# A change to a kernel

A Trainium2 kernel in Tile for eight cores. Each change is traced through the code before it is run; then its result is given, and at the end why.

## The inputs

From the reference program:

~~~python
D_MODEL = 1024
BATCH = 1
SEQ = 256
DEPTH = 2
GRID_W = 64
CTX_LEN = 256
HEAD_DIM = 64
ROPE_THETA = 10000.0
EPS = 1e-6
N_SUB = 3
N_MOD = 3 * N_SUB
D_FF = 2816
S5_WIDTH = D_MODEL // 2
S5_GROUP = 16
S5_GROUPS = S5_WIDTH // S5_GROUP
S5_STATE = 64
S5_MIN_STEP = 1e-3
S5_MAX_STEP = 1e-1
GA_HEADS = (D_MODEL // 2) // HEAD_DIM
GA_KV = GA_HEADS // 4
AB_IN = S5_WIDTH + (GA_HEADS + 2 * GA_KV) * HEAD_DIM
Q_BLOCK = 128
WIN_HEADS = D_MODEL // HEAD_DIM
WIN_KV = WIN_HEADS // 4
WINDOW = 128
WIN_BLOCK = 128
WIN_IN = (WIN_HEADS + 2 * WIN_KV) * HEAD_DIM
N_EVEN = (DEPTH + 1) // 2
N_ODD = DEPTH // 2
kernel_name = 'hybrid_s5_gqa_swa_macaron_dit'
_drawn_inputs = setup_float32
def setup_float32(seed: int = 0) -> dict:
    key = jax.random.key(0)
    ks = iter(jax.random.split(key, 32))
    f32 = jnp.float32
    def nrm(shape, scale):
        return scale * jax.random.normal(next(ks), shape, f32)
    d = D_MODEL
    g, p, hh = S5_GROUPS, S5_STATE, S5_GROUP
    return {
        'x': nrm((BATCH, SEQ, d), 1.0),
        'c': nrm((BATCH, d), 1.0),
        'ctx': nrm((BATCH, CTX_LEN, d), 1.0),
        'c_ctx': nrm((d,), 1.0),
        'mod_w': nrm((DEPTH, d, N_MOD * d), 0.5 * d ** -0.5),
        'mod_b': nrm((DEPTH, N_MOD * d), 0.01),
        'norm_g': 1.0 + nrm((DEPTH, N_SUB, d), 0.02),
        'ffn_wg': nrm((DEPTH, 2, d, D_FF), d ** -0.5),
        'ffn_wu': nrm((DEPTH, 2, d, D_FF), d ** -0.5),
        'ffn_wd': nrm((DEPTH, 2, D_FF, d), D_FF ** -0.5),
        'w_out': nrm((DEPTH, d, d), d ** -0.5),
        'qk_norm': 1.0 + nrm((DEPTH, 2, HEAD_DIM), 0.02),
        'ab_w_in': nrm((N_EVEN, d, AB_IN), d ** -0.5),
        's5_lam_re': -0.5 + nrm((N_EVEN, 2, g, p), 0.01),
        's5_lam_im': jnp.pi * jnp.arange(p, dtype=f32) + nrm((N_EVEN, 2, g, p), 0.01),
        's5_b_re': nrm((N_EVEN, 2, g, p, hh), (2 * hh) ** -0.5),
        's5_b_im': nrm((N_EVEN, 2, g, p, hh), (2 * hh) ** -0.5),
        's5_c_re': nrm((N_EVEN, 2, g, hh, p), p ** -0.5),
        's5_c_im': nrm((N_EVEN, 2, g, hh, p), p ** -0.5),
        's5_log_step': jax.random.uniform(next(ks), (N_EVEN, 2, g), f32,
                                          math.log(S5_MIN_STEP), math.log(S5_MAX_STEP)),
        's5_d': nrm((N_EVEN, S5_WIDTH), 1.0),
        's5_glu_w': nrm((N_EVEN, 2, S5_WIDTH, S5_WIDTH), S5_WIDTH ** -0.5),
        'win_w_in': nrm((N_ODD, d, WIN_IN), d ** -0.5),
        'win_sink': nrm((N_ODD, WIN_HEADS), 0.5),
    }
def setup_float32(seed=0):
    import zlib
    import numpy as np
    out = dict(_drawn_inputs(seed))
    spreads = {}
    factors = {'mod_b': 5.682,
     'norm_g': 8.0,
     'qk_norm': 8.0,
     's5_lam_re': 64.0,
     's5_lam_im': 37.736,
     's5_b_re': 51.808,
     's5_b_im': 53.976,
     's5_c_re': 53.112,
     's5_c_im': 55.536,
     's5_log_step': 42.336,
     'win_sink': 8.0}
    for name, (base, spread) in spreads.items():
        noise = np.random.default_rng([zlib.crc32(name.encode()), seed]).standard_normal(out[name].shape)
        drawn = base * np.exp(spread * noise) if base else spread * noise
        out[name] = jnp.asarray(drawn.astype(out[name].dtype))
    for name, factor in factors.items():
        out[name] = (out[name] * factor).astype(out[name].dtype)
    return out
def setup_inputs():
    return {k: jnp.asarray(v).astype(jnp.bfloat16) for k, v in setup_float32(0).items()}
~~~

## The kernel

This version passes the check below. Parts that the changes do not touch are left out, as marked.

~~~python
import math
import numpy as np
import ml_dtypes
from concourse import mybir
import concourse.bass as bass
AF = mybir.ActivationFunctionType
ALU = mybir.AluOpType
AX = mybir.AxisListType
BF = mybir.dt.bfloat16
F16 = mybir.dt.float16
F32 = mybir.dt.float32
I32 = mybir.dt.int32
PSUM = bass.MemoryType.PSUM
CORES = ("core_a", "core_b", "hbm")
GROUP = [list(range(8))]
EPS = 1e-6
CH = ((0, 128), (128, 128), (256, 96))
def input_shard_spec():
    return {
        "x": (None, CORES, None),
        "ctx": (None, CORES, None),
        "c": (None, CORES),
# ... lines 23 to 37 left out
def rope_tables():
    inv = 10000.0 ** (-np.arange(16, dtype=np.float32) / 16)
    n = np.arange(256)
    r, col = (n // 64).astype(np.float32), (n % 64).astype(np.float32)
    ang = np.concatenate([r[:, None] * inv, col[:, None] * inv], -1)
    cos, sin = np.cos(ang), np.sin(ang)
    c2 = np.concatenate([cos, cos], -1).reshape(2, 128, 64).transpose(1, 0, 2)
    s2 = np.concatenate([-sin, sin], -1).reshape(2, 128, 64).transpose(1, 0, 2)
    return np.ascontiguousarray(np.concatenate([c2, s2], 1).astype(np.float32))
class K:
    def __init__(self, tc, ins, outs):
        self.tc, self.nc, self.ins, self.out = tc, tc.nc, ins, outs[0]
        self.n = 0
    def nm(self, p):
        self.n += 1
        return f"{p}_{self.n}"
    def t(self, pool, shape, dtype, tag):
        return pool.tile(shape, dtype, tag=tag, name=self.nm(tag))
    def constants(self):
        nc, P = self.nc, self.cst
        kk = np.arange(128)
        m0 = np.where(kk[None, :] <= kk[:, None], 0.0, -1e30)
# ... lines 60 to 62 left out
        self.cb = P.tile([128, 384], BF, name="cb")
        self.idb = self.cb[:, 0:128]
        self.mask = self.cb[:, 128:384].rearrange("p (i k) -> p i k", i=2)
        self.id16 = P.tile([128, 128], F16, name="id16")
        self.ones = P.tile([128, 128], BF, name="ones")
        self.warm = P.tile([128, 1], F32, name="warm")
# ... lines 69 to 77 left out
        self.cf = P.tile([128, 320], F32, name="cf")
# ... lines 79 to 88 left out
        self.ch = P.tile([128, 1856], F16, name="ch")
        self.selI = self.ch[0:64, 0:960].rearrange("p (g c) -> p g c", g=4)
        self.selO = self.ch[:, 960:1856].rearrange("p (t c) -> p t c", t=8)
    def load_first(self):
        nc, P, ins = self.nc, self.cst, self.ins
        self.xin = self.t(self.hTp, [64, 1024], BF, "hk")
        self.cin = P.tile([128, 2], BF, name="cin")
        self.mbn = P.tile([72, 2, 128], BF, name="mbn")
        self.ngn = P.tile([48, 128], BF, name="ngn")
# ... lines 98 to 105 left out
    def load_small(self):
        nc, P, ins = self.nc, self.cst, self.ins
        self.lamn = P.tile([8, 2, 64], BF, name="lamn")
        self.lsn = P.tile([4, 2], BF, name="lsn")
        self.bn = P.tile([128, 2, 4, 16], BF, name="bn")
        self.cn = P.tile([64, 2, 2, 64], BF, name="cn")
        self.dB = P.tile([128, 64], BF, name="dB")
        self.qkb = P.tile([128, 2, 128], BF, name="qkb")
        self.sinkb = P.tile([128, 2], BF, name="sinkb")
        yield self.lsn[:], ins["s5_log_step"][0].rearrange("d g -> g d")
        yield self.lamn[0:4], ins["s5_lam_re"][0].rearrange("d g p -> g d p")
        yield self.lamn[4:8], ins["s5_lam_im"][0].rearrange("d g p -> g d p")
        yield self.cf[:], self.cf_d[:, :]
        for r, n in enumerate(("s5_c_re", "s5_c_im")):
            yield self.cn[:, r], ins[n][0].rearrange("d g h p -> (g h) d p")
        for r, n in enumerate(("s5_b_re", "s5_b_im")):
            for d in range(2):
                yield self.bn[d * 64:d * 64 + 64, r], ins[n][0, d].rearrange("g p h -> p g h")
        yield self.dB[:], ins["s5_d"].rearrange("o p -> (o p)").partition_broadcast(128)
        yield self.qkb[:].rearrange("p a b -> p (a b)"), ins["qk_norm"].rearrange("l a b -> (l a b)").partition_broadcast(128)
        yield self.sinkb[:], ins["win_sink"].rearrange("o h -> (o h)").partition_broadcast(128)
        yield self.ch[:], self.ch_d[:, :]
    def load_mod(self, l, j0, j1, step=12):
        for j in range(j0, j1, step):
            c = slice(j * 128, (j + step) * 128)
            yield self.modw[l][:, c], self.ins["mod_w"][l][:, c]
    def load_ffn(self, l, i):
        ins = self.ins
        wg = self.t(self.wff, [128, 8, 352], BF, "wg")
        wu = self.t(self.wff, [128, 8, 352], BF, "wu")
        wd = self.t(self.wff, [128, 3, 1024], BF, "wd")
        self.ff[l, i] = (wg, wu, wd)
        for w, n in ((wg, "ffn_wg"), (wu, "ffn_wu")):
            for k in (0, 4):
                yield w[:, k:k + 4], ins[n][l, i].rearrange("(k p) f -> p k f", p=128)[:, k:k + 4]
        for c, (o, n) in enumerate(CH):
            yield wd[0:n, c, :], ins["ffn_wd"][l, i][o:o + n]
    def load_mix(self, l):
        ins, pid = self.ins, self.pid
        w = self.t(self.wmx, [128, 8, 256], BF, "win")
        self.win[l] = w
        src = (ins["ab_w_in"] if l == 0 else ins["win_w_in"])[0]
        if l == 0:
            cols = ((0, 64, pid * 64), (64, 64, pid * 64 + 512), (128, 64, (pid // 4) * 64 + 1024), (192, 64, (pid // 4) * 64 + 1152))
        else:
            cols = ((0, 128, pid * 128), (128, 64, (pid // 2) * 64 + 1024), (192, 64, (pid // 2) * 64 + 1280))
        for o, m, st in cols:
            yield w[:, :, o:o + m], src[:, bass.ds(st, m)].rearrange("(k p) n -> p k n", p=128)
    def perm(self, src, c):
        return src.rearrange("(R c l) n -> c R l n", R=8, c=4)[c]
    def load_wout(self, l):
        w = self.t(self.wmx, [128, 8, 1024], BF, "wout")
        src = self.ins["w_out"][l]
        self.wout[l] = w
        n = 8 if l == 1 else 4
        for c in range(0, 8 - n):
            yield w[:, 4 + c, :], self.perm(src[512:1024], c)
        for k in range(0, n, 2):
            yield w[:, k:k + 2, :], src.rearrange("(k p) n -> p k n", p=128)[:, k:k + 2]
    def load_glu(self):
        w = self.wmx.tile([128, 2, 4, 512], BF, name="wglu")
        self.glu = w
        for z in range(2):
            for c in range(4):
                yield w[:, z, c, :], self.perm(self.ins["s5_glu_w"][0, z], c)
    def silu_c(self):
        nc, P = self.nc, self.cst
        t = P.tile([128, 2], F32, name="ct")
        a = P.tile([128, 2], F32, name="ca")
        self.cs = P.tile([128, 2], F16, name="cs")
        nc.scalar.activation(t[:], self.cin[:], AF.Tanh, scale=0.5)
        nc.vector.tensor_scalar(out=a[:], in0=t[:], scalar1=0.5, scalar2=0.5, op0=ALU.mult, op1=ALU.add)
        nc.vector.tensor_tensor(out=self.cs[:], in0=a[:], in1=self.cin[:], op=ALU.mult)
    def params(self):
        nc, P = self.nc, self.cst
        self.mbT = P.tile([128, 2, 72], F32, name="mbT")
        self.ngT = P.tile([128, 48], F32, name="ngT")
        ps = self.t(self.ps_mx, [128, 1024], BF, "mx")
        for l in range(2):
            nc.tensor.transpose(ps[:, l * 72:l * 72 + 72], self.mbn[:, l, :], self.idb[0:72, 0:72])
        nc.tensor.transpose(ps[:, 144:192], self.ngn[:], self.idb[0:48, 0:48])
        nc.vector.tensor_copy(self.mbT[:].rearrange("p l j -> p (l j)"), ps[:, 0:144])
        nc.vector.tensor_copy(self.ngT[:], ps[:, 144:192])
    def rope_params(self):
        nc, P = self.nc, self.cst
        V = nc.vector
        self.rA = P.tile([128, 2, 2, 2, 64], F32, name="rA")
        self.rB = P.tile([128, 2, 2, 2, 64], F32, name="rB")
        self.qkg = P.tile([128, 2, 2, 64], F32, name="qkg")
        self.sinkf = P.tile([128, 2], F32, name="sinkf")
        self.nsink = P.tile([128, 2], F32, name="nsink")
        V.tensor_copy(self.sinkf[:], self.sinkb[:])
        V.tensor_scalar(out=self.nsink[:], in0=self.sinkb[:], scalar1=-1.0, scalar2=None, op0=ALU.mult)
        q = self.qkb[:].rearrange("p l (a d) -> p l a d", a=2)
        V.tensor_scalar(out=self.qkg[:, :, 0], in0=q[:, :, 0], scalar1=0.125, scalar2=None, op0=ALU.mult)
        V.tensor_copy(self.qkg[:, :, 1], q[:, :, 1])
        yield 0, 0.1, 0, 9
        for l in range(2):
            for a in range(2):
                g = self.qkg[:, l, a]
                gs = g.rearrange("p (h j) -> p h j", h=2)
                nc.gpsimd.tensor_tensor(out=self.rA[:, l, a], in0=self.rope[:, 0:2, :],
                                in1=g.unsqueeze(1).to_broadcast([128, 2, 64]), op=ALU.mult)
                for h in range(2):
                    nc.gpsimd.tensor_tensor(out=self.rB[:, l, a, :, h * 32:h * 32 + 32],
                                    in0=self.rope[:, 2:4, h * 32:h * 32 + 32],
                                    in1=gs[:, 1 - h:2 - h, :].to_broadcast([128, 2, 32]), op=ALU.mult)
                yield 0, 0.1, 0, 9
    def mods(self, l, j0, j1):
        nc, tc = self.nc, self.tc
        nj = j1 - j0
        part = self.cst.tile([128, nj * 2], F32, name=self.nm("mpart"))
        for jb in range(j0, j1, 24):
# ... lines 219 to 222 left out
            if jb + 24 < j1:
                yield 0.9, 0, 0.3
        allp = self.t(self.tmp, [128, 1152], F32, "mall")[:, 0:nj * 16].rearrange("p (r j) -> p r j", r=8)
        with tc.collective(replica_groups=GROUP, shared_outs=[allp], sems=1, stream="mod") as cc:
            inc = cc.remote_dma_broadcast_einops(allp, part[:], remote_sem=cc.sems[0], repeat="R p k -> S p R k")
# ... lines 228 to 232 left out
        for i in range(3):
# ... lines 234 to 236 left out
            for s in (1, 0):
                G = self.cst.tile([128, 8], F32, name=f"G{l}{i}{s}")
                nc.vector.scalar_tensor_tensor(out=G[:], in0=m[:, b + 8:b + 16, s], scalar=1.0,
                                               in1=self.ngT[:, (l * 3 + i) * 8:(l * 3 + i) * 8 + 8], op0=ALU.add, op1=ALU.mult)
                gt = self.cst.tile([128, 8], F32, name=f"gt{l}{i}{s}")
                nc.vector.tensor_scalar(out=gt[:], in0=m[:, b + 16:b + 24, s], scalar1=16.0 if i != 1 else 1.0, scalar2=None, op0=ALU.mult)
                self.G[l, i, s], self.gt[l, i, s] = G, gt
        yield 0, 1.0, 0
    def init_x(self):
        nc = self.nc
        ps = self.t(self.ps_mx, [128, 1024], BF, "mx")
        for k in range(8):
            nc.tensor.transpose(ps[:, k * 64:k * 64 + 64], self.xin[:, k * 128:(k + 1) * 128], self.idb[0:64, 0:64])
        v = ps[:, 0:512].rearrange("p (k s t) -> p s k t", k=8, s=2)
        for s in (1, 0):
            nc.vector.tensor_copy(self.X[s][:], v[:, s])
    def newton(self, y, w, shape):
        nc = self.nc
        t = self.t(self.tmp, shape, F32, "nw_t%d" % shape[1])
        nc.vector.tensor_scalar(out=y[:].bitcast(I32), in0=w[:].bitcast(I32), scalar1=-0.5, scalar2=519526879.0, op0=ALU.mult, op1=ALU.add)
        for _ in range(2):
            nc.vector.tensor_tensor(out=t[:], in0=y[:], in1=y[:], op=ALU.mult)
            nc.vector.tensor_tensor(out=t[:], in0=t[:], in1=w[:], op=ALU.mult)
            nc.vector.scalar_tensor_tensor(out=y[:], in0=t[:], scalar=1.5, in1=y[:], op0=ALU.add, op1=ALU.mult)
    def norm_stat(self, s):
        nc = self.nc
        X = self.X[s]
        sq = self.t(self.tmp, [128, 8, 32], BF, f"sq{s}")
        nc.scalar.activation(sq[:], X[:], AF.Square)
        return sq
    def norm_rs(self, s, sq):
        nc = self.nc
        ps = self.t(self.ps_sm, [128, 512], F32, "sm")
        for k in range(8):
            nc.tensor.matmul(ps[:, 0:32], lhsT=self.ones[:], rhs=sq[:, k, :], start=(k == 0), stop=(k == 7))
        w = self.t(self.tmp, [128, 32], F32, f"nw_w{s}")
        y = self.t(self.tmp, [128, 32], F32, f"nw_y{s}")
        nc.vector.tensor_scalar(out=w[:], in0=ps[:, 0:32], scalar1=-0.5, scalar2=-0.5 * EPS, op0=ALU.mult, op1=ALU.add)
        self.newton(y, w, [128, 32])
        return y
    def times(self, out, x, y, axis):
        self.nc.vector.tensor_tensor(out=out, in0=x, in1=y.unsqueeze(axis).to_broadcast([128, 8, 32]), op=ALU.mult)
    def norm_send(self, s, l, i, xg):
        nc, tc = self.nc, self.tc
        h = self.t(self.tmp, [128, 8, 32], F16, f"h{s}")
        nc.vector.tensor_tensor(out=h[:], in0=xg[:], in1=self.modT[l][:, i * 24:i * 24 + 8, s].unsqueeze(2).to_broadcast([128, 8, 32]), op=ALU.add)
        hT = self.t(self.hTp, [128, 8, 8, 32], F16, f"hT{s}")
        with tc.collective(replica_groups=GROUP, shared_outs=[hT[:]], sems=1, stream=f"s{s}") as cc:
            inc = cc.remote_dma_broadcast_einops(hT[:], h[:], remote_sem=cc.sems[0], repeat="R p k t -> S p R k t")
            cc.wait_inc(cc.sems[0], inc, acquire=[hT[:]])
        self.hT[s] = hT
    def norm(self, s, l, i):
        sq = self.norm_stat(s)
        yield from self.wait(self.ev["mods", l, i])
        xg = self.t(self.tmp, [128, 8, 32], F32, f"xg{s}")
        self.times(xg[:], self.X[s][:], self.G[l, i, s][:], 2)
        yield 0, 0.35, 0.3
        y = self.norm_rs(s, sq)
        self.times(xg[:], xg[:], y[:], 1)
        self.norm_send(s, l, i, xg)
        yield 0.25, 2.0, 2.6, 6 - s
    def ffn(self, s, l, i):
        nc, tc = self.nc, self.tc
        yield from self.wait(self.ev["ffw", l, i // 2])
        hT = self.hT[s]
        wg, wu, wd = self.ff[l, i // 2]
# ... lines 303 to 315 left out
        src = self.t(self.rsp, [128, 8, 8, 32], F16, f"rs{s}")
        yield from self.wait(self.ev["mods", l, i])
        gt = self.gt[l, i, s]
        for mp in range(4):
# ... lines 320 to 342 left out
        X = self.X[s][:].rearrange("p k t -> p (k t)")
        nc.vector.tensor_tensor(out=X, in0=X, in1=ps[:, 0:256], op=ALU.add)
        yield 1.05, 0.35, 0.1
    def qk_norm(self, s, l, z, nq, nk, rope):
        nc = self.nc
        V = nc.vector
        nh = nq + nk
        tl = lambda dt, n: self.t(self.tmp, [128, 2, 3, 64], dt, f"{n}{s}")[:, :, 0:nh]
        sq = tl(F32, "qsq")
# ... lines 352 to 380 left out
    def proj_nat(self, s, l, hT, c0, n):
        nc = self.nc
        hk = self.t(self.hTp, [128, 8, 256], F16, "hk")
        nc.vector.tensor_copy(hk[:].rearrange("p k (R t) -> p k R t", R=8), hT[:].rearrange("p R k t -> p k R t"))
        ps = self.t(self.ps_mx, [128, 2, 256], F32, "mx")
        for i in range(2):
            for k in range(8):
                nc.tensor.matmul(ps[:, i, 0:n], lhsT=hk[:, k, i * 128:(i + 1) * 128], rhs=self.win[l][:, k, c0:c0 + n], start=(k == 0), stop=(k == 7))
        return ps
# ... lines 390 to 408 left out
    def p_transpose(self, s, dst, nt):
        nc = self.nc
        psp = self.t(self.ps_mx, [128, 8, 128], F16, "mx")
        for j in range(nt):
            nc.tensor.transpose(psp[:, j], self.p[s][:, j * 128:(j + 1) * 128], self.id16[:])
        nc.scalar.activation(dst, psp[:, 0:nt], AF.Copy)
    def mixer_ab(self, s):
# ... lines 416 to 418 left out
        for k in range(8):
            nc.tensor.matmul(psu[0:64, 0:256], lhsT=w[:, k, 0:64], rhs=hT[:, :, k, :], start=(k == 0), stop=(k == 7))
        u = self.t(self.tmp, [64, 256], F16, f"s5u{s}")
        nc.scalar.activation(u[:], psu[0:64, 0:256], AF.Copy)
        msrc = self.t(self.mxp, [128, 8, 32], F16, f"ms{s}")
        yield 1.05, 0, -0.5
        ps = self.proj_nat(s, 0, hT, 64, 192)
        z = self.t(self.tmp, [128, 2, 2, 64], F32, f"zwl{s}")
        nc.scalar.activation(z[:].rearrange("p i h d -> p i (h d)"), ps[:, :, 0:128], AF.Copy)
        base = 0 if s == 1 else 2
        nc.scalar.activation(self.v0[:, base:base + 2, 64:128], ps[:, :, 128:192], AF.Copy)
        yield 1.6, 0, 0
        ev = self.event("half", s)
        self.spawn(self.attention(s, z, msrc), ev)
        yield from self.s5(s, u, msrc)
        yield from self.wait(ev)
        cat = self.t(self.mxp, [128, 8, 32], F16, f"cat{s}")
        with tc.collective(replica_groups=GROUP, shared_outs=[cat[:]], sems=1, stream=f"s{s}") as cc:
# ... lines 437 to 440 left out
    def attention(self, s, z, msrc):
        nc = self.nc
        base = 0 if s == 1 else 2
        yield from self.qk_norm(s, 0, z[:], 1, 1, s == 0)
        o = self.qo[s]
        pst = self.t(self.ps_mx, [128, 1024], F16, "mx")
        for a in (1, 0):
            for i in range(2):
                nc.tensor.transpose(pst[0:64, (a * 2 + i) * 128:(a * 2 + i + 1) * 128], o[:, i, a, :], self.id16[:])
        qT = self.t(self.tmp, [64, 256], F16, f"qT{s}")
        nc.scalar.activation(self.k0[:, base * 128:base * 128 + 256], pst[0:64, 256:512], AF.Copy)
        nc.scalar.activation(qT[:], pst[0:64, 0:256], AF.Copy)
        yield 0.4, 0, 0.6
        if s == 1:
            self.event("kv").set()
        else:
            yield from self.wait(self.event("kv"))
        nk = 256 if s == 1 else 512
        nt = nk // 128
        pT = self.t(self.tmp, [128, 4, 256], F16, f"pT{s}")
        for i in range(2):
            pss = self.t(self.ps_mx, [128, 512], F32, "mx")
# ... lines 463 to 467 left out
        for j in range(nt):
            nc.tensor.matmul(pso[:, 0:256], lhsT=self.v0[:, j, :], rhs=pT[:, j], start=(j == 0), stop=(j == nt - 1))
        nc.scalar.activation(msrc[64:128].rearrange("p S t -> p (S t)"), pso[64:128, 0:256], AF.Copy)
        yield 0.5, 0, 0.4
    def reduce_angle(self, r, ang, k):
        V = self.nc.vector
        M = 12582912.0
        hi = 6.28125
        lo = 2 * math.pi - hi
        V.tensor_scalar(out=k, in0=ang, scalar1=1 / (2 * math.pi), scalar2=M, op0=ALU.mult, op1=ALU.add)
        V.tensor_scalar(out=k, in0=k, scalar1=M, scalar2=None, op0=ALU.subtract)
        V.scalar_tensor_tensor(out=r, in0=k, scalar=-hi, in1=ang, op0=ALU.mult, op1=ALU.add)
        V.scalar_tensor_tensor(out=r, in0=k, scalar=-lo, in1=r, op0=ALU.mult, op1=ALU.add)
        V.tensor_scalar(out=r, in0=r, scalar1=3.1415925, scalar2=-3.1415925, op0=ALU.min, op1=ALU.max)
    def cmul(self, outr, outi, ar, ai, br, bi, t1, t2, eng=None, neg=False):
        E = eng or self.nc.vector
        E.tensor_tensor(out=t1, in0=ar, in1=br, op=ALU.mult)
        E.tensor_tensor(out=t2, in0=ai, in1=bi, op=ALU.mult)
        E.tensor_tensor(out=outr, in0=t1, in1=t2, op=ALU.subtract)
        E.tensor_tensor(out=t1, in0=ar, in1=bi, op=ALU.mult)
        E.tensor_tensor(out=t2, in0=ai, in1=br, op=ALU.mult)
        if neg:
            E.tensor_scalar(out=t1, in0=t1, scalar1=-1.0, scalar2=None, op0=ALU.mult)
        E.tensor_tensor(out=outi, in0=t1, in1=t2, op=ALU.subtract if neg else ALU.add)
    def s5_setup(self):
        nc, P, T = self.nc, self.cst, self.tmp
        V, Q = nc.vector, nc.gpsimd
        f = lambda n, w: T.tile([128, w], F32, name="s5_" + n, tag="s5_" + n)[:]
        self.H = [P.tile([128, 2, 4, 32], F16, name=f"s5H{s}") for s in range(2)]
        Q.memset(self.H[1][:], 0.0)
        self.car = P.tile([128, 2, 4], F32, name="s5car")
        CLp = self.t(self.hTp, [128, 2, 4, 240], F16, "hk")
        Q.memset(CLp[:], 0.0)
        ls8 = T.tile([4, 2, 64], BF, name="ls8", tag="ls8")
        V.tensor_copy(ls8[:], self.lsn[:].unsqueeze(2).to_broadcast([4, 2, 64]))
        ps = self.t(self.ps_mx, [128, 1024], BF, "mx")
        nc.tensor.transpose(ps[:, 0:8], self.lamn[:].rearrange("g d p -> g (d p)"), self.idb[0:8, 0:8])
        nc.tensor.transpose(ps[:, 8:12], ls8[:].rearrange("g d p -> g (d p)"), self.idb[0:4, 0:4])
        for r in range(2):
            nc.tensor.transpose(ps[:, 64 + r * 64:128 + r * 64], self.cn[:, r].rearrange("q d p -> q (d p)"), self.idb[0:64, 0:64])
        re, im, dt = f("re", 4), f("im", 4), f("dt", 4)
        nc.scalar.activation(dt, ps[:, 8:12], AF.Exp)
        V.tensor_scalar(out=re, in0=ps[:, 0:4], scalar1=-1e-4, scalar2=None, op0=ALU.min)
        V.tensor_copy(im, ps[:, 4:8])
        C = T.tile([128, 2, 4, 16], F32, name="s5C", tag="s5C")
        V.tensor_copy(C[:].rearrange("p r g h -> p (r g h)"), ps[:, 64:192])
        a, b, th = f("a", 4), f("b", 4), f("th", 4)
        V.tensor_tensor(out=a, in0=re, in1=dt, op=ALU.mult)
        V.tensor_tensor(out=b, in0=im, in1=dt, op=ALU.mult)
        nc.scalar.activation(th, a, AF.Tanh, scale=0.5)
        k4, br = f("k4", 4), f("br", 4)
        self.reduce_angle(br, b, k4)
        yield 0, 1.5, 0.3, 9
        NE = 48
        ang, rd, kk, sn, cs, mg = (T.tile([128, 4, NE], F32, name=n, tag=n)[:] for n in ("s5ang", "s5rd", "s5kk", "s5sn", "s5cs", "s5mg"))
        E = self.s5e[:, 0:NE].unsqueeze(1).to_broadcast([128, 4, NE])
# ... lines 524 to 546 left out
        Q.tensor_tensor(out=em, in0=th, in1=t4, op=ALU.mult)
        Q.tensor_scalar(out=em, in0=em, scalar1=2.0, scalar2=None, op0=ALU.mult)
        Q.tensor_tensor(out=re, in0=re, in1=u4, op=ALU.mult)
        Q.tensor_tensor(out=im, in0=im, in1=u4, op=ALU.mult)
        Q.tensor_scalar(out=im, in0=im, scalar1=-1.0, scalar2=None, op0=ALU.mult)
        Q.tensor_tensor(out=h1, in0=h1, in1=h1, op=ALU.mult)
        Q.tensor_scalar(out=h1, in0=h1, scalar1=-2.0, scalar2=None, op0=ALU.mult)
        Q.tensor_scalar(out=c1, in0=h1, scalar1=1.0, scalar2=None, op0=ALU.add)
        Q.tensor_tensor(out=xr, in0=em, in1=c1, op=ALU.mult)
        Q.tensor_tensor(out=xr, in0=xr, in1=h1, op=ALU.add)
        Q.tensor_scalar(out=em, in0=em, scalar1=1.0, scalar2=None, op0=ALU.add)
        Q.tensor_tensor(out=xi, in0=em, in1=s1, op=ALU.mult)
        fr, fi = f("fr", 4), f("fi", 4)
        self.cmul(fr, fi, xr, xi, re, im, u5, v4, eng=Q)
        Bb = T.tile([128, 2, 4, 16], F32, name="s5Bb", tag="s5Bb")
        b1 = T.tile([128, 2, 4, 16], F32, name="s5b1", tag="s5b1")
        sh = [128, 4, 16]
        frb, fib = fr.unsqueeze(2).to_broadcast(sh), fi.unsqueeze(2).to_broadcast(sh)
        self.cmul(Bb[:, 0], Bb[:, 1], self.bn[:, 0], self.bn[:, 1], frb, fib, b1[:, 0], b1[:, 1], eng=Q)
        Brep = T.tile([128, 2, 4, 8, 16], F16, name="s5Brep", tag="pT1")
        Q.tensor_copy(Brep[:].rearrange("p r g t h -> p (r g) t h"), Bb[:].rearrange("p r g h -> p (r g) h").unsqueeze(2).to_broadcast([128, 8, 8, 16]))
        dsc = T.tile([128, 4, 16], F32, name="s5dsc", tag="s5dsc")
        Q.tensor_tensor(out=dsc[:], in0=self.dB[:].rearrange("p (g h) -> p g h", h=16),
                        in1=self.s5e[:, 48:64].unsqueeze(1).to_broadcast([128, 4, 16]), op=ALU.mult)
        V.tensor_tensor(out=cs, in0=cs, in1=cs, op=ALU.mult)
        V.tensor_scalar(out=cs, in0=cs, scalar1=-2.0, scalar2=1.0, op0=ALU.mult, op1=ALU.add)
        pr, pi = (T.tile([128, 4, 16], F32, name=n, tag=n)[:] for n in ("s5pr", "s5pi"))
        V.tensor_tensor(out=pr, in0=cs[:, :, 0:16], in1=mg[:, :, 0:16], op=ALU.mult)
        V.tensor_tensor(out=pi, in0=sn[:, :, 0:16], in1=mg[:, :, 0:16], op=ALU.mult)
        yield 0, 0.9, 0, 9
        CL = P.tile([128, 2, 4, 128], F16, name="s5CY")
        t1, t2 = (T.tile([128, 2, 8, 16], F32, name=n, tag=n)[:, 0] for n in ("s5t10", "s5t20"))
        v3 = lambda x: x.rearrange("p (t h) -> p t h", h=16)
        for g in range(4):
            pw = lambda src: src[:, g, 8:16].unsqueeze(2).to_broadcast([128, 8, 16])
            hb = lambda r: C[:, r, g].unsqueeze(1).to_broadcast([128, 8, 16])
            self.cmul(v3(CL[:, 0, g]), v3(CL[:, 1, g]), hb(0), hb(1), pw(pr), pw(pi), t1, t2, neg=True)
            yield 0, 1.4, 0, 9
        self.CY = CL
        BL = T.tile([128, 2, 4, 8, 16], F16, name="s5BL", tag="pT0")
        for g in range(4):
            pw = lambda src: src[:, g, 0:8].unsqueeze(2).to_broadcast([128, 8, 16])
            hb = lambda r: Bb[:, r, g].unsqueeze(1).to_broadcast([128, 8, 16])
            self.cmul(BL[:, 0, g], BL[:, 1, g], hb(0), hb(1), pw(pr), pw(pi), t1, t2)
            yield 0, 1.2, 0, 9
        m8 = lambda x: x.rearrange("p r g c -> p (r g) c")
        V.tensor_copy(m8(CLp[0:64, :, :, 112:240]), m8(CL[0:64]))
        V.tensor_copy(m8(CLp[64:128, :, :, 0:128]), m8(CL[64:128]))
        yield 0, 0.6, 0, 9
        Kl = T.tile([128, 4, 240], F16, name="s5Kl", tag="s5Kl")
        self.M = P.tile([128, 4, 128], F16, name="s5M")
        for half in range(2):
            pk = self.t(self.ps_mx, [128, 2, 256], F32, "mx")
            for g2_ in range(2):
                g = half * 2 + g2_
                for r in range(2):
                    nc.tensor.matmul(pk[:, g2_, 0:240], lhsT=Brep[:, r, g].rearrange("p t h -> p (t h)"), rhs=CLp[:, r, g], start=(r == 0), stop=(r == 1))
            hs = slice(half * 2, half * 2 + 2)
            nc.scalar.activation(Kl[:, hs], pk[:, :, 0:240], AF.Copy)
            V.tensor_tensor(out=Kl[:, hs, 112:128], in0=dsc[:, hs], in1=pk[:, :, 112:128], op=ALU.add)
            yield 0, 0.2, 0, 9
        for tau in range(8):
            sl = slice(tau * 16, tau * 16 + 16)
            Q.dma_start(out=self.M[sl], in_=Kl[sl, :, (7 - tau) * 16:(7 - tau) * 16 + 128])
        pb = self.t(self.ps_mx, [128, 2, 4, 128], F16, "mx")
        for r in range(2):
            for g in range(4):
                nc.tensor.transpose(pb[:, r, g], BL[:, r, g].rearrange("p t h -> p (t h)"), self.id16[:])
        self.BLT = P.tile([128, 2, 4, 128], F16, name="s5BLT")
        nc.scalar.activation(self.BLT[:], pb[:], AF.Copy)
        self.rot = P.tile([128, 2, 4, 32], F32, name="s5rot")
        self.unr = P.tile([128, 2, 4, 32], F32, name="s5unr")
        for i, src in enumerate((cs, sn)):
            Q.tensor_copy(self.unr[:, i], src[:, :, 16:48])
            V.tensor_copy(self.rot[0:64, i], src[0:64, :, 16:48])
            V.tensor_copy(self.rot[64:128, i], src[64:128, :, 16:48][:, :, ::-1])
        self.r8t = P.tile([128, 2, 4, 32], F32, name="s5r8t")
        self.r8 = P.tile([128, 4], F32, name="s5r8")
# ... lines 625 to 629 left out
    def s5(self, s, u, msrc):
        nc, T = self.nc, self.tmp
        V = nc.vector
        yield from self.wait(self.event("s5"))
        pU = self.t(self.ps_mx, [128, 4, 32], F32, "mx")
        for g in range(4):
            for tau in range(8):
                nc.tensor.matmul(pU[:, g], lhsT=self.selI[:, g, 112 - 16 * tau:240 - 16 * tau], rhs=u[:, tau::8], start=(tau == 0), stop=(tau == 7))
        U = self.t(T, [128, 4, 32], F16, f"s5U{s}")
# ... lines 639 to 641 left out
        for r in range(2):
            for g in range(4):
                nc.tensor.matmul(pX[:, r, g], lhsT=self.BLT[:, r, g], rhs=U[:, g], start=True, stop=True)
        t1 = self.t(T, [128, 2, 4, 32], F32, f"s5t1{s}")
        t2 = self.t(T, [128, 2, 4, 32], F32, f"s5t2{s}")
        z = self.t(T, [128, 2, 4, 32], F32, f"s5z{s}")
        fl = lambda a: a.rearrange("p g c -> p (g c)")
        def by(tab, i):
            return tab[:, i:i + 1].rearrange("p r g c -> p r (g c)").to_broadcast([128, 2, 128])
        w = lambda a: a[:].rearrange("p r g c -> p r (g c)")
        V.tensor_tensor(out=w(t1), in0=w(pX), in1=by(self.rot, 0), op=ALU.mult)
        V.tensor_tensor(out=w(t2), in0=w(pX), in1=by(self.rot, 1), op=ALU.mult)
        for r, op in ((0, ALU.add), (1, ALU.subtract)):
            V.tensor_tensor(out=z[0:64, r], in0=t1[0:64, r], in1=t2[0:64, 1 - r], op=op)
            V.tensor_tensor(out=z[64:128, r, :, ::-1], in0=t1[64:128, r], in1=t2[64:128, 1 - r], op=op)
        yield 0.25, 1.6, 0
        if s == 0:
            yield from self.wait(self.event("car"))
            cr = self.t(T, [128, 2, 4], F32, f"s5cr{s}")
            V.tensor_tensor(out=cr[:], in0=self.car[:], in1=self.r8[:].unsqueeze(1).to_broadcast([128, 2, 4]), op=ALU.mult)
# ... lines 662 to 664 left out
        V.tensor_tensor_scan(out=f2(y), data0=f2(self.r8t), data1=f2(z), initial=0.0, op0=ALU.mult, op1=ALU.add)
        V.tensor_tensor(out=w(t1), in0=w(y), in1=by(self.unr, 0), op=ALU.mult)
        V.tensor_tensor(out=w(t2), in0=w(y), in1=by(self.unr, 1), op=ALU.mult)
        H = self.H[s]
        yield 0, 1.4, 0
        for r, op in ((0, ALU.subtract), (1, ALU.add)):
            V.tensor_tensor(out=H[0:64, r, :, 1:32], in0=t1[0:64, r, :, 0:31], in1=t2[0:64, 1 - r, :, 0:31], op=op)
            V.tensor_tensor(out=H[64:128, r, :, 0:31][:, :, ::-1], in0=t1[64:128, r, :, 0:31], in1=t2[64:128, 1 - r, :, 0:31], op=op)
            if s == 1:
                V.tensor_tensor(out=self.car[:, r], in0=t1[:, r, :, 31], in1=t2[:, 1 - r, :, 31], op=op)
        if s == 1:
            V.tensor_copy(self.H[0][0:64, :, :, 0], self.car[0:64])
            V.tensor_copy(self.H[0][64:128, :, :, 31], self.car[64:128])
            self.event("car").set()
        yield 0, 1.0, 0
        pY = self.t(self.ps_mx, [128, 4, 32], F32, "mx")
# ... lines 681 to 699 left out
    def mix_out(self, s, l):
# ... lines 701 to 722 left out
        t = self.t(self.tmp, [128, 8, 32], F32, f"xg{s}")
        yield from self.wait(self.ev["mods", l, 1])
        self.times(t[:], ps[:, 0:256].rearrange("p (k t) -> p k t", k=8), self.gt[l, 1, s][:], 2)
        nc.vector.tensor_tensor(out=self.X[s][:], in0=self.X[s][:], in1=t[:], op=ALU.add)
# ... lines 727 to 743 left out
    def mixer_win(self):
# ... lines 745 to 754 left out
        for a in (2, 0, 1):
            for i in range(2):
                nc.tensor.transpose(pst[0:64, (a * 2 + i) * 128:(a * 2 + i + 1) * 128], o[:, i, a, :], self.id16[:])
        qT = self.t(self.tmp, [64, 512], F16, "qT1")
        nc.scalar.activation(self.k1[:, 256:512], pst[0:64, 512:768], AF.Copy)
        nc.vector.tensor_copy(qT[:], pst[0:64, 0:512])
        yield 0.6, 0.5, 0.2
        yield from self.wait(self.event("kv1"))
        pT = [self.t(self.tmp, [128, 4, 256], F16, f"pT{h}") for h in range(2)]
        evs = []
        for h in range(2):
            ev = self.event("head", h)
            self.spawn(self.win_head(h, qT, pT), ev)
            evs.append(ev)
        for ev in evs:
            yield from self.wait(ev)
        pso = self.t(self.ps_mx, [128, 512], F32, "mx")
        for h in range(2):
            vs = slice(64, 192) if h == 0 else slice(0, 128)
            for j in range(4):
                nc.tensor.matmul(pso[:, 0:256], lhsT=self.v1[:, j, vs], rhs=pT[h][:, j], start=(h == 0 and j == 0), stop=(h == 1 and j == 3))
        msrc = self.t(self.mxp, [128, 8, 32], F16, f"ms{s}")
        nc.scalar.activation(msrc[:].rearrange("p S t -> p (S t)"), pso[:, 0:256], AF.Copy)
# ... lines 778 to 783 left out
    def win_head(self, h, qT, pT):
        nc = self.nc
        for i in range(2):
            pss = self.t(self.ps_mx, [128, 512], F32, "mx")
            nc.tensor.matmul(pss[:], lhsT=qT[:, (h * 2 + i) * 128:(h * 2 + i + 1) * 128], rhs=self.k1[:], start=True, stop=False)
            mc = 256 + (1 - i) * 128
            nc.tensor.matmul(pss[:, mc:mc + 128], lhsT=self.idb, rhs=self.mask[:, i], start=False, stop=True)
            yield from self.softmax_tile(h, pss[:], 512, sink=h)
            self.p_transpose(h, pT[h][:, :, i * 128:(i + 1) * 128], 4)
            yield 0.3, 0, 0.6
    def final(self):
        nc, tc = self.nc, self.tc
        xb = self.t(self.tmp, [128, 8, 32], BF, "sq0")
        nc.vector.tensor_copy(xb[:], self.X[0][:])
        ps = self.t(self.ps_mx, [32, 8, 128], BF, "mx")
        for k in range(8):
            nc.tensor.transpose(ps[:, k], xb[:, k], self.idb[:])
        mine = self.t(self.tmp, [32, 1024], BF, "pT0")
        every = self.t(self.big, [128, 9216], BF, "big")[0:32, 0:8192].rearrange("p (r f) -> p r f", r=8)
        nc.vector.tensor_copy(mine[:], ps[:].rearrange("p k f -> p (k f)"))
# ... lines 804 to 807 left out
    def run(self):
        nc, tc = self.nc, self.tc
        self.ff, self.win, self.wout = {}, {}, {}
        self.G, self.gt, self.rcv, self.cat = {}, {}, {}, {}
        with tc.sbuf_pool(name="cst", bufs=1) as self.cst, tc.sbuf_pool(name="wmx", bufs=1) as self.wmx, \
                tc.sbuf_pool(name="wff", bufs=2) as self.wff, tc.sbuf_pool(name="tmp", bufs=1) as self.tmp, \
                tc.sbuf_pool(name="tm2", bufs=2) as self.tm2, tc.sbuf_pool(name="big", bufs=1) as self.big, \
                tc.sbuf_pool(name="hTp", bufs=1) as self.hTp, tc.sbuf_pool(name="rsp", bufs=1) as self.rsp, \
                tc.sbuf_pool(name="mxp", bufs=1) as self.mxp, \
                tc.tile_pool(name="pfg", bufs=1, space=PSUM) as self.ps_fg, tc.tile_pool(name="pfd", bufs=2, space=PSUM) as self.ps_fd, \
                tc.tile_pool(name="pmx", bufs=3, space=PSUM) as self.ps_mx, tc.tile_pool(name="psm", bufs=1, space=PSUM) as self.ps_sm:
            ms = tc.manual_schedule(engines={mybir.EngineType.PE, mybir.EngineType.Activation, mybir.EngineType.DVE, mybir.EngineType.SP})
            ms.__enter__()
            P = self.cst
            self.modw = {}
            self.modw[0] = self.t(self.big, [128, 9216], BF, "big")
            self.modT = [P.tile([128, 72, 2], F32, name=f"modT{l}") for l in range(2)]
            self.X = [P.tile([128, 8, 32], F32, name=f"X{s}") for s in range(2)]
            self.k0 = P.tile([64, 512], F16, name="k0")
            self.k1 = P.tile([64, 512], F16, name="k1")
            self.v0 = P.tile([128, 4, 128], F16, name="v0")
            self.v1 = P.tile([128, 4, 192], F16, name="v1")
            self.pid = nc.sync.partition_id()
            self.hT, self.qo, self.p = {}, {}, {}
            self.ev, self.heap, self.seq, self.counts = {}, [], 0, {}
            self.pe_free = self.dve_free = self.now = 0.0
            self.constants()
            self.load_first()
            self.silu_c()
            self.first = self.load_ffn(0, 0)
            for _ in range(2):
                d, src = next(self.first)
                nc.sync.dma_start(out=d, in_=src)
            for d, src in self.load_small():
                nc.gpsimd.dma_start(out=d, in_=src)
            nc.gpsimd.memset(self.v0[:], 0.0)
            nc.gpsimd.memset(self.v1[:], 0.0)
            for l in range(2):
                for i in range(3):
                    self.event("mods", l, i)
                    self.event("ffw", l, i // 2)
            self.spawn(self.startup())
            while self.heap:
                self.tick()
            assert not [k for k, e in self.ev.items() if not e.on], [k for k, e in self.ev.items() if not e.on]
            self.final()
            ms.__exit__(None, None, None)
    def loads(self, gen):
        for dst, src in gen:
            self.nc.sync.dma_start(out=dst, in_=src)
    def event(self, *key):
        if key not in self.ev:
            self.ev[key] = Event(self)
        return self.ev[key]
    def wait(self, ev):
        while not ev.on:
            yield ev
    def count(self, *key):
        self.counts[key] = self.counts.get(key, 0) + 1
        if self.counts[key] == 2:
            self.event(*key).set()
    def spawn(self, gen, done=None, at=None, prio=0):
        self.push(self.now if at is None else at, gen, done, prio)
    def push(self, t, gen, done, prio=0):
        self.seq += 1
        self.heap.append((prio, self.seq, t, gen, done))
    def tick(self):
        first = min(e[2] for e in self.heap)
        horizon = max(first, self.pe_free)
        ready = [x for x in self.heap if x[2] <= horizon]
        bg = [x for x in ready if x[0] == 9]
        e = min(bg) if bg and self.dve_free <= self.pe_free + 0.5 else min(ready)
        self.heap.remove(e)
        prio, _, t, gen, done = e
        self.now = max(self.now, t)
        r = next(gen, None)
        if r is None:
            if done is not None:
                done.set(t)
        elif isinstance(r, Event):
            r.parked.append((gen, done, prio))
        else:
            pe, dve, lat, *p = r
            if pe:
                self.pe_free = t = max(t, self.pe_free) + pe
            if dve:
                self.dve_free = t = max(t, self.dve_free) + dve
            self.push(t + lat, gen, done, p[0] if p else 0)
    def startup(self):
        nc = self.nc
        V = nc.vector
        V.tensor_copy(self.id16[:], self.idb)
        m0 = self.mods(0, 0, 24)
        next(m0)
        for _ in self.issue([next(self.first), next(self.first)], 2):
            pass
        self.init_x()
        sq = {s: self.norm_stat(s) for s in (1, 0)}
        self.params()
        y = {}
        xg = {}
        for s in (1, 0):
            y[s] = self.norm_rs(s, sq[s])
            xg[s] = self.t(self.tmp, [128, 8, 32], F32, f"xg{s}")
            self.times(xg[s][:], self.X[s][:], y[s][:], 1)
        bg = self.s5_setup()
        next(bg), next(bg)
        for _ in m0:
            pass
        for s in (1, 0):
            self.times(xg[s][:], xg[s][:], self.G[0, 0, s][:], 2)
            self.norm_send(s, 0, 0, xg[s])
        self.ev["mods", 0, 0].set()
        self.spawn(self.loader())
        next(bg), next(bg), next(bg)
        self.spawn(bg, self.event("s5"), at=0.0, prio=9)
        self.spawn(self.rope_params(), self.event("rope"), at=6.0, prio=9)
        self.spawn(self.mods_rest(), at=4.0)
        self.spawn(self.stream_c(), at=3.0)
        self.spawn(self.stream_l(), at=3.1, prio=6)
        yield 0, 0, 0
    def mods_rest(self):
        yield from self.wait(self.event("modB"))
        yield from self.mods(0, 24, 72)
        self.ev["mods", 0, 1].set()
        self.ev["mods", 0, 2].set()
        self.event("modw1").set()
        yield from self.wait(self.event("modC"))
        yield from self.mods(1, 0, 72)
        for i in range(3):
            self.ev["mods", 1, i].set()
    def issue(self, gen, n):
        items = list(gen)
        for j in range(0, len(items), n):
            a = items[j][0]
            while len(a.shape) > 2:
                a = a[:, 0]
            self.nc.scalar.activation(a[0:1, 0:1], self.ones[0:1, 0:1], AF.Copy)
            for d, src in items[j:j + n]:
                self.nc.sync.dma_start(out=d, in_=src)
            yield 0, 0, 1.7 * n, 1
    def loader(self):
        yield from self.issue(self.first, 3)
        self.ev["ffw", 0, 0].set()
        yield from self.issue(self.load_mod(0, 24, 72), 1)
        self.event("modB").set()
        yield from self.issue(self.load_mix(0), 2)
        self.event("win", 0).set()
        yield from self.issue(self.load_glu(), 3)
        yield from self.issue(self.load_wout(0), 2)
        yield from self.issue(self.load_ffn(0, 1), 2)
        self.ev["ffw", 0, 1].set()
        yield from self.wait(self.event("modw1"))
        self.modw[1] = self.t(self.big, [128, 9216], BF, "big")
        yield from self.issue(self.load_mod(1, 0, 72), 1)
        self.event("modC").set()
        yield from self.wait(self.event("ffn", 0, 0))
        yield from self.issue(self.load_ffn(1, 0), 2)
        self.ev["ffw", 1, 0].set()
        yield from self.wait(self.event("mixed"))
        yield from self.issue(self.load_mix(1), 2)
        self.event("win", 1).set()
        yield from self.wait(self.event("wout", 0, 0))
        yield from self.issue(self.load_wout(1), 2)
        self.event("woutl1").set()
        yield from self.wait(self.event("ffn", 0, 1))
        yield from self.issue(self.load_ffn(1, 1), 2)
        self.ev["ffw", 1, 1].set()
    def stream_c(self):
        yield from self.ffn(1, 0, 0)
        yield from self.norm(1, 0, 1)
        yield from self.wait(self.event("win", 0))
        yield from self.wait(self.event("s5"))
        yield from self.wait(self.event("rope"))
        yield from self.mixer_ab(1)
        yield from self.mix_out(1, 0)
# ... lines 984 to 987 left out
        yield from self.norm(1, 1, 1)
        yield from self.wait(self.event("win", 1))
        yield from self.win_kv()
    def stream_l(self):
        yield from self.ffn(0, 0, 0)
        yield from self.norm(0, 0, 1)
        yield from self.wait(self.event("win", 0))
        yield from self.wait(self.event("s5"))
        yield from self.wait(self.event("rope"))
        yield from self.mixer_ab(0)
        self.event("mixed").set()
        yield from self.mix_out(0, 0)
        yield from self.norm(0, 0, 2)
# ... lines 1001 to 1003 left out
        yield from self.norm(0, 1, 1)
        yield from self.wait(self.event("win", 1))
        yield from self.mixer_win()
        yield from self.wait(self.event("woutl1"))
        yield from self.mix_out(0, 1)
        yield from self.norm(0, 1, 2)
        yield from self.ffn(0, 1, 2)
class Event:
    def __init__(self, k):
        self.k, self.on, self.parked = k, False, []
    def set(self, t=None):
        self.on = True
        for gen, done, prio in self.parked:
            self.k.push(self.k.now if t is None else max(t, self.k.now), gen, done, prio)
        self.parked = []
def kernel(tc, ins, outs):
    K(tc, ins, outs).run()
~~~

## The check

Each version is built for the chip and then run in the instruction-level simulator with its race detector on. The run must end, and the outputs must be finite and agree with the reference within bounds. A version can fail by a data race, a semaphore race, a deadlock, NaN or inf, wrong values, a read of memory that it has not written, or a refusal by the build. The simulator fills memory that was never written with NaN and refuses most reads of bytes that still belong to an earlier tile. Tile gives a tile its slot at its first write; tiles of one tag take their slots in the order in which the code first writes them, while other ready work may be reordered; a deadlock over slots is found when the kernel is built.

## Change 1, to the kernel above

~~~diff
--- before.py
+++ after.py
@@ -189,6 +189,7 @@
     def rope_params(self):
         nc, P = self.nc, self.cst
         V = nc.vector
+        yield from self.wait(self.event("small"))
         self.rA = P.tile([128, 2, 2, 2, 64], F32, name="rA")
         self.rB = P.tile([128, 2, 2, 2, 64], F32, name="rB")
         self.qkg = P.tile([128, 2, 2, 64], F32, name="qkg")
@@ -493,11 +494,8 @@
         nc, P, T = self.nc, self.cst, self.tmp
         V, Q = nc.vector, nc.gpsimd
         f = lambda n, w: T.tile([128, w], F32, name="s5_" + n, tag="s5_" + n)[:]
-        self.H = [P.tile([128, 2, 4, 32], F16, name=f"s5H{s}") for s in range(2)]
-        Q.memset(self.H[1][:], 0.0)
         self.car = P.tile([128, 2, 4], F32, name="s5car")
-        CLp = self.t(self.hTp, [128, 2, 4, 240], F16, "hk")
-        Q.memset(CLp[:], 0.0)
+        CLp = self.CLp
         ls8 = T.tile([4, 2, 64], BF, name="ls8", tag="ls8")
         V.tensor_copy(ls8[:], self.lsn[:].unsqueeze(2).to_broadcast([4, 2, 64]))
         ps = self.t(self.ps_mx, [128, 1024], BF, "mx")
@@ -576,6 +574,7 @@
         yield 0, 0.9, 0, 9
         CL = P.tile([128, 2, 4, 128], F16, name="s5CY")
         t1, t2 = (T.tile([128, 2, 8, 16], F32, name=n, tag=n)[:, 0] for n in ("s5t10", "s5t20"))
+        t3, t4_ = (T.tile([128, 2, 8, 16], F32, name=n, tag=n)[:, 0] for n in ("s5t11", "s5t21"))
         v3 = lambda x: x.rearrange("p (t h) -> p t h", h=16)
         for g in range(4):
             pw = lambda src: src[:, g, 8:16].unsqueeze(2).to_broadcast([128, 8, 16])
@@ -584,11 +583,14 @@
             yield 0, 1.4, 0, 9
         self.CY = CL
         BL = T.tile([128, 2, 4, 8, 16], F16, name="s5BL", tag="pT0")
-        for g in range(4):
+        for g in (2, 3, 0, 1):
             pw = lambda src: src[:, g, 0:8].unsqueeze(2).to_broadcast([128, 8, 16])
             hb = lambda r: Bb[:, r, g].unsqueeze(1).to_broadcast([128, 8, 16])
-            self.cmul(BL[:, 0, g], BL[:, 1, g], hb(0), hb(1), pw(pr), pw(pi), t1, t2)
-            yield 0, 1.2, 0, 9
+            if g >= 2:
+                self.cmul(BL[:, 0, g], BL[:, 1, g], hb(0), hb(1), pw(pr), pw(pi), t3, t4_, eng=Q)
+            else:
+                self.cmul(BL[:, 0, g], BL[:, 1, g], hb(0), hb(1), pw(pr), pw(pi), t1, t2)
+                yield 0, 1.2, 0, 9
         m8 = lambda x: x.rearrange("p r g c -> p (r g) c")
         V.tensor_copy(m8(CLp[0:64, :, :, 112:240]), m8(CL[0:64]))
         V.tensor_copy(m8(CLp[64:128, :, :, 0:128]), m8(CL[64:128]))
@@ -838,10 +840,14 @@
             for _ in range(2):
                 d, src = next(self.first)
                 nc.sync.dma_start(out=d, in_=src)
-            for d, src in self.load_small():
+            self.small = self.load_small()
+            for _ in range(11):
+                d, src = next(self.small)
                 nc.gpsimd.dma_start(out=d, in_=src)
-            nc.gpsimd.memset(self.v0[:], 0.0)
-            nc.gpsimd.memset(self.v1[:], 0.0)
+            self.H = [P.tile([128, 2, 4, 32], F16, name=f"s5H{s}") for s in range(2)]
+            self.CLp = self.t(self.rsp, [128, 2, 4, 240], F16, "rr0")
+            for t in (self.v0, self.v1, self.H[1], self.CLp):
+                nc.vector.memset(t[:], 0.0)
             for l in range(2):
                 for i in range(3):
                     self.event("mods", l, i)
@@ -904,22 +910,19 @@
         self.init_x()
         sq = {s: self.norm_stat(s) for s in (1, 0)}
         self.params()
-        y = {}
-        xg = {}
         for s in (1, 0):
-            y[s] = self.norm_rs(s, sq[s])
-            xg[s] = self.t(self.tmp, [128, 8, 32], F32, f"xg{s}")
-            self.times(xg[s][:], self.X[s][:], y[s][:], 1)
+            y = self.norm_rs(s, sq[s])
+            xg = self.t(self.tmp, [128, 8, 32], F32, f"xg{s}")
+            self.times(xg[:], self.X[s][:], y[:], 1)
+            for _ in m0:
+                pass
+            self.times(xg[:], xg[:], self.G[0, 0, s][:], 2)
+            self.norm_send(s, 0, 0, xg)
+        self.ev["mods", 0, 0].set()
         bg = self.s5_setup()
-        next(bg), next(bg)
-        for _ in m0:
-            pass
-        for s in (1, 0):
-            self.times(xg[s][:], xg[s][:], self.G[0, 0, s][:], 2)
-            self.norm_send(s, 0, 0, xg[s])
-        self.ev["mods", 0, 0].set()
+        for _ in range(4):
+            next(bg)
         self.spawn(self.loader())
-        next(bg), next(bg), next(bg)
         self.spawn(bg, self.event("s5"), at=0.0, prio=9)
         self.spawn(self.rope_params(), self.event("rope"), at=6.0, prio=9)
         self.spawn(self.mods_rest(), at=4.0)
@@ -949,6 +952,8 @@
     def loader(self):
         yield from self.issue(self.first, 3)
         self.ev["ffw", 0, 0].set()
+        yield from self.issue(self.small, 4)
+        self.event("small").set()
         yield from self.issue(self.load_mod(0, 24, 72), 1)
         self.event("modB").set()
         yield from self.issue(self.load_mix(0), 2)
~~~

### Trace

1. Hunks in diff order.
- `rope_params` gains `yield from self.wait(self.event("small"))` ahead of its tiles and reads.
- `s5_setup` no longer creates `H` or zeroes `H[1]`; `CLp` becomes `self.CLp`.
- New temporaries `t3`, `t4_` use tags `s5t11`, `s5t21`.
- The BL loop runs in order 2, 3, 0, 1, with g 2 and 3 on Pool and no yield.
- `run` issues 11 small loads on Pool, creates `H` and `CLp` (pool `rsp`, tag `rr0`), and zeroes four tiles on Vector.
- `startup` merges two loops over s, finishes `m0` inside, and advances `bg` four times after the sends.
- `loader` issues the rest of `self.small` and sets event `small`.

2. Which loads are postponed? The `load_small` yields are: lsn 1, lamn 2 and 3, cf 4, cn 5 and 6, bn 7 to 10 (two r times two d), dB 11, qkb 12, sinkb 13, ch 14. `range(11)` therefore stops after dB, and three items remain. All tiles and attributes are made at the first `next`, so `self.qkb` and the others exist. `s5_setup` reads lsn, lamn, cn, bn, dB and `s5e`. The first five are among the eleven; `s5e` is presumably a view of `cf`, but its defining line is left out.

3. Who reads qkb, sinkb and ch first? The printed readers of qkb and sinkb are in `rope_params`, after the new wait. `selI`, a view of `ch`, is read in `s5`, reached through `mixer_ab`. Both streams wait for `rope` before it, and `rope` is set when `rope_params` ends, after `small`. Thus the ch DMA precedes the selI matmul in code, and the tracked dependency orders their completion. The id16 tile comes from `idb`, not ch. Hidden readers in 524-546 and 625-629 cannot be checked.

4. Is `issue(self.small, 4)` legal? `list(gen)` has 3 items, so there is one trip, j = 0. `a` is the qkb view [128, 256], already two-dimensional. ScalarE writes one bf16 element of it from `ones`, then SP issues three DMAs. The DMAs have matching dtypes as far as printed (bf16, and ch as F16), so no cast is asked of the SP queue; the Trainium skill reserves casts for GpSimd. The one-element write and the DMA over it form a tracked write-after-write. The loader yields 6.8, then sets the event.

5. Can the event be missed? `small` is created by whichever of `rope_params` and `loader` asks first. `wait` is a loop on `ev.on`, and `set` pushes parked entries with their priority. The loader reaches the set after `first`, with no wait in between, so no cycle forms among generators, and the final assertion finds `small` on.

6. The zero fills. `v0`, `v1`, `H[1]` and `CLp` are F16 SBUF tiles, legal for Vector. `H[0]` had no memset before either. Its columns 1:32 on partitions 0:64 and 0:31 on 64:128 come from the s = 0 scan, and columns 0 and 31 from `car`, so all its bytes are written. In `CLp` the copies fill 112:240 on the lower half and 0:128 on the upper; the rest is zero from the memset. Both run on Vector, and the dependency is tracked.

7. Does tag `rr0` collide? `CLp` occupies 2*4*240*2 = 3840 bytes. The lines that would use `rr0` (likely in `ffn`, 320-342) are left out. If it is the stream-0 receive buffer, its first write must come after the last code read of `CLp`, in the pk matmuls; otherwise Tensor's fixed order could close a deadlock over the slot. A simulated `tick` run helps. After startup bg is ready at 0 while both streams start at 3 and 3.1. The loader issues three items and returns at 5.1, so both streams park on `ffw` until then. bg alone consumes about 5 of Vector time up to 5.1.

8. How much of bg is left at that point? From the CL loop: 4*1.4 + 2*1.2 + 0.6 + 2*0.2 = 9.0. Up to 0.9 or a little more of earlier work may also remain, the hidden yields being unknown. About 4 to 5 is left at 5.1. Stream 0 has priority 6 behind stream 1 and must do its whole gate, up and down product before its exchange: 3 chunks of 16 matmuls at N = 256 plus 24 or so down matmuls, roughly 7 of Tensor time, and stream 1 usually takes as much. The rule `dve_free <= pe_free + 0.5` prefers bg whenever Vector is not ahead, so bg finishes around 10 to 14 while stream 0's exchange falls later. rr0 is then written after CLp's last read. This closes on an estimate, not on a printed line.

9. Vacating `hk`: the order was xin, CLp, hk; it is now xin, then `hk` in `proj_nat`. xin is last read in `init_x`, well before.

10. New Pool work. `t3` and `t4_` are [2, 8, 16] F32 tiles, 1024 bytes each, and the s = 1 tiles `s5t11`, `s5t21` in `s5` are [2, 4, 32] F32, also 1024. `s5` waits for event `s5`, so those come later in code and no space is added. In `cmul`, for g = 2, Pool reads Bb and pr/pi and writes BL[:, 0, 2] and BL[:, 1, 2]; g = 3 reuses the temporaries. No operand is in PSUM. The Trainium skill warns that consecutive Pool instructions are not a barrier between Q7 cores. Here each core reads only partitions it wrote itself, and Tile's tracked dependencies order Pool's own accesses as well as those to Vector's pr/pi. All four g slices are written before the transposes.

11. The startup loop. With s = 1, y, xg and `times` are made, then `m0` is drained, which creates `G[0, 0, 1]` and `G[0, 0, 0]`. With s = 0 the drained generator gives nothing and G exists. `ngT` comes from `params`, ahead of the drain as before. `sq[0]` keeps its own tag until the second trip. `nw_t32` and the single `ps_sm` buffer are used by s = 1 and then s = 0, with readers issued before the next writer. Sends use streams s1 then s0, the same order on every core.

12. Later order: `modB` moves 6.8 later, so streams park on `mods` in `norm` and resume. `big` is still retaken after `modw1`, after the layer-0 products. BL (`pT0`) and Brep (`pT1`) are read before event `s5` lets attention take those tags.

13. Weighing: no fault is established. The riskiest new access is CLp under tag `rr0`, closed by the parked `wait(self.ev["ffw", l, i // 2])` and by bg's preference in `tick`; a deadlock there is the remaining risk. The forecast is that the version passes.

Verdict before the run: it passes the check (chance of passing: 80 in 100).

### Result

The version passed the check.

## Why change 1 passed

A near version read memory that it had not written, or went out of bounds:

~~~text
concourse.bass_interp.WorkerFailure: Worker process crashed during simulation: 1 (exit code 1), 2 (exit code 1), 3 (exit code 1), 4 (exit code 1), 6 (exit code 1), 8 (exit code 1)
Worker 1 raised RuntimeError: Attempt to read data for sbuf tensor dB_183 (id: 35) accessed memory that's uninitialized
(The other workers' errors are in this exception's `raised`, and on stderr.)
~~~

From that version to this one:

~~~diff
--- before.py
+++ after.py
@@ -190,4 +190,5 @@
         nc, P = self.nc, self.cst
         V = nc.vector
+        yield from self.wait(self.event("small"))
         self.rA = P.tile([128, 2, 2, 2, 64], F32, name="rA")
         self.rB = P.tile([128, 2, 2, 2, 64], F32, name="rB")
@@ -841,5 +842,5 @@
                 nc.sync.dma_start(out=d, in_=src)
             self.small = self.load_small()
-            for _ in range(10):
+            for _ in range(11):
                 d, src = next(self.small)
                 nc.gpsimd.dma_start(out=d, in_=src)
@@ -953,4 +954,5 @@
         self.ev["ffw", 0, 0].set()
         yield from self.issue(self.small, 4)
+        self.event("small").set()
         yield from self.issue(self.load_mod(0, 24, 72), 1)
         self.event("modB").set()
~~~

The split of `load_small` could most easily have broken at the boundary of the early loads. Counting yields: lsn is 1, lamn 2 and 3, cf 4, cn 5 and 6, bn 7 to 10, dB 11, then qkb, sinkb and ch. `s5_setup` reads `self.dB[:]` when it forms `dsc`, and no event stands before that read, so dB must be issued beforehand; `for _ in range(11)` does it.

The near version used `range(10)`. It left dB to the loader, which is spawned only after `startup` has advanced `bg`, and the message names `dB_183` as uninitialized. The rule comes from the code and the message: a read traced before its producing DMA has no write to depend on, since Tile orders accesses as they are traced.

The three remaining loads are guarded by the other differing lines. `rope_params` is spawned at 6.0 with prio 9, and reads qkb and sinkb. `yield from self.wait(self.event("small"))` holds it until the loader has traced those DMAs and run `self.event("small").set()`. The `ch` load is traced by then too, and `mixer_ab`, whose `s5` reads `selI`, comes after the wait on `rope`. The message shows only the dB fault; what the missing wait alone would do is not run.

On a chip. No chip run of this version is shown, and a pass in the simulator leaves that open.

The trace in hindsight. The forecast was right. Steps 2 and 3 decided it, with step 5 for the event.

Step 5 holds: between `first` and the set, `issue` yields only times, and no Event wait intervenes. The count in step 7, "The loader issues three items", also holds: `load_ffn` yields 4 + 3 = 7, four are taken earlier and three remain. The Tensor and finish times of step 8 are guesses, and so is the amount of bg work it takes to be left, since the yields in the left-out lines decide how far the four advances in `startup` reach.

Steps 7 and 8 rested on left-out `ffn` lines. The pass settles the build-time doubt over `rr0`. Step 2 guessed the origin of `s5e`.

To carry over. When a load generator is split so that part of it is issued later, count its yields up to each tensor and check that every reader is traced after its own DMA, either because the load is in the early part or because an event set after the late part stands before the read.
